# A change to a kernel

A Trainium2 kernel in raw Bass. Each change is traced through the code before it is run; then its result is given, and at the end why.

## The inputs

From the reference program:

~~~python
D_MODEL = 2048
BATCH = 1
SEQ = 256
DEPTH = 2
MEM_LEN = 256
HEAD_DIM = 128
MIX_W = D_MODEL
MEM_HEADS = 4
MEM_W = MEM_HEADS * HEAD_DIM
POOL_W = MIX_W - MEM_W
POOL_WINDOWS = (2, 4, 8, 16)
POOL_GROUPS = len(POOL_WINDOWS)
POOL_GC = POOL_W // POOL_GROUPS
NSA_W = MIX_W - MEM_W
NSA_HEADS = NSA_W // HEAD_DIM
NSA_KV_HEADS = 4
NSA_GROUP = NSA_HEADS // NSA_KV_HEADS
NSA_KV_W = NSA_KV_HEADS * HEAD_DIM
CMP_LEN = 32
CMP_STRIDE = 16
CMP_HID = 256
SEL_LEN = 64
SEL_TOPK = 16
WINDOW = 512
Q_CHUNK = 32
ROT_DIM = HEAD_DIM // 4
ROPE_THETA = 500000.0
NORM_EPS = 1e-6
FORCE_SCORE = 1e4
NEG_INF = -1e30
DEPTH_2 = 1
CHUNK = 64
Q_BLOCK = 128
HEAD_DIM_2 = 64
N_HEADS_DIFF = D_MODEL // (4 * HEAD_DIM_2)
N_HEADS_SB = D_MODEL // (4 * HEAD_DIM_2)
N_HEADS_CH = D_MODEL // (4 * HEAD_DIM_2)
DIFF_WIDTH = N_HEADS_DIFF * 2 * HEAD_DIM_2
SB_WIDTH = N_HEADS_SB * HEAD_DIM_2
CH_WIDTH = N_HEADS_CH * HEAD_DIM_2
MIX_WIDTH = DIFF_WIDTH + SB_WIDTH + CH_WIDTH
LEFT_CHUNKS = 8
def setup_inputs(seed=0):
    out = dict(first_inputs(seed))
    for name, value in second_inputs(seed + 1).items():
        if name != "x":
            out[name + "_2"] = value
    return out
def setup_inputs(seed=0):
    import zlib
    import numpy as np
    out = dict(_drawn_inputs(seed))
    spreads = {}
    factors = {'mem_norm_g': 8.0,
     'kv_norm_g': 5.76,
     'lambda_q2_2': 8.0,
     'lambda_k2_2': 7.136,
     'diff_subln_2': 2.77,
     'sb_norm_2': 2.828,
     'ch_norm_2': 2.772,
     'conv_b_2': 7.008,
     'cmp_pe': 5.885,
     'lambda_q1_2': 64.0,
     'lambda_k1_2': 8.0,
     'ffn_norm_2': 3.381}
    for name, (base, spread) in spreads.items():
        noise = np.random.default_rng([zlib.crc32(name.encode()), seed]).standard_normal(out[name].shape)
        drawn = base * np.exp(spread * noise) if base else spread * noise
        out[name] = jnp.asarray(drawn.astype(out[name].dtype))
    for name, factor in factors.items():
        out[name] = (out[name] * factor).astype(out[name].dtype)
    return out
~~~

## The kernel

This version passes the check below. Parts that the changes do not touch are left out, as marked.

~~~python
from contextlib import ExitStack
import math
import numpy as np
import concourse.bass as bass
from concourse import mybir
F32 = mybir.dt.float32
F32R = mybir.dt.float32r
I32 = mybir.dt.int32
BF16 = mybir.dt.bfloat16
ALU = mybir.AluOpType
ACT = mybir.ActivationFunctionType
AX = mybir.AxisListType
D = 2048
T = 256
# ... lines 15 to 17 left out
NR = 3
UWP = UW + 64
SHIFT = 8
# ... lines 21 to 48 left out
def constants():
# ... lines 50 to 74 left out
    half = 16
    inv = np.power(np.float32(500000.0), -np.arange(half, dtype=np.float32) * np.float32(2.0) / np.float32(32)).astype(np.float32)
    put("inv", np.concatenate([inv, inv])[:, None])
    put("sgn", np.where(a < 16, -1.0, 1.0)[:, None])
    return c
EPV = (1e-6, 1e-5, 1e-12)
SCALE = float(np.float32(128 ** -0.5))
# ... lines 82 to 88 stand in the diff
MPIECE = [(0, 0), (256, 128), (128, 256), (384, 384)]
NORM = {n: i for i, n in enumerate(("mem_c", "x_c", "kv", "kv_c", "eff", "eff_c", "eff_a", "ffn"))}
HEAD = {"mem0": 0, "nsa": 4, "mem1": 16}
YAT = {"mem0": 0, "pool": 4, "nsa": 16, "mem1": 28, "ch": 32, "sb": 36, "diff": 40}
ZAT = {t: i for i, t in enumerate([("zm", 0, j) for j in range(4)] + [("z", j) for j in range(12)]
                                  + [("zq", j) for j in range(12)] + [("zm", 1, j) for j in range(4)])}
def mem_piece(j):
    return [f"l_mem{n}" for n, (a, b) in enumerate(MEMP) if a <= j < b][0]
# ... lines 97 to 99 left out
    for _ in range(2):
# ... lines 101 to 114 left out
    def wait_ge(self, name, value):
        if self.met.get(name, 0) < value:
            self.e.wait_ge(self.sems[name], value)
            self.met[name] = value
# ... lines 119 to 133 left out
    for _ in range(n):
        yield
    yield from steps
class Plan:
    def __init__(self, A):
        self.A = A
        self.units, self.end, self.bank, self.out, self.half, self.zb = [], {}, {}, {}, {}, []
# ... lines 141 to 143 left out
    def unit(self, ap, n, shift=0):
        self.units.append((ap, n, shift))
    def take(self, tile):
        self.bank[tile] = ("g", self.takes % 2)
        self.takes += 1
    def close(self, tile, by="out"):
        self.end[tile] = len(self.units)
# ... lines 151 to 192 left out
    def down(self, hv):
# ... lines 194 to 215 left out
def plan(A):
    P = Plan(A)
# ... lines 218 to 242 left out
    P.between = P.compress()
# ... lines 244 to 251 left out
    for _ in P.between:
# ... lines 253 to 277 left out
    for hv in range(2):
        first = 22 * hv
        if hv == 0:
            P.group([(n, j) for j in range(2) for n in ("wg", "wu")], "gu")
            first = 2
# ... lines 283 to 287 left out
class Memory:
    def __init__(self, nc, ctx):
        def alloc(stack, name, shape, dt=F32):
            return stack.enter_context(nc.sbuf_tensor("s_" + name, shape, dt))
        def fix(name, shape, dt=F32):
            return alloc(ctx, name, shape, dt)
        self.ST = fix("stage", [128, NS, UW])
# ... lines 295 to 297 left out
        self.WH, self.WL = self.W[:, :, 0, :], self.W[:, :, 1, :]
        self.X = fix("x", [128, KT, T])
# ... lines 300 to 311 left out
        self.EPS = fix("eps", [128, 4])
# ... lines 313 to 322 left out
        self.PSS = ctx.enter_context(nc.psum_tensor("pss", [128, 2, 512], F32))
        self.PST = ctx.enter_context(nc.psum_tensor("pst", [128, 2, 512], F32))
        self.PSO = [ctx.enter_context(nc.psum_tensor(f"pso{i}", [128, 512], F32)) for i in range(2)]
# ... lines 326 to 358 left out
        self.VCMP = alloc(l1, "vcmp", [128, 4, 128])
# ... lines 360 to 370 left out
        self.PCS = alloc(l1p, "pcs", [128, 2, 3, 4, 32])
# ... lines 372 to 397 left out
        ff = ExitStack()
        self.HID = alloc(ff, "hid", [128, 2, 22, T], F32R)
        self.GG = [alloc(ff, f"gg{i}", [128, T]) for i in range(2)]
        self.CV = [alloc(ff, f"cv{i}", [128, T]) for i in range(2)]
        self.UU = [alloc(ff, f"uu{i}", [128, T]) for i in range(2)]
        self.HH = [alloc(ff, f"hh{i}", [128, T]) for i in range(2)]
# ... lines 404 to 410 stand in the diff
        ff.close()
        all_.close()
    def con(self, n, w, rows=128):
# ... lines 414 to 422 left out
    def weights(self, c, part, n, shift):
        if n == KT * 36:
            return self.gate_weights(c % NR)[:, :, 36 * part:36 * part + 36]
        return self.W[:, c % NR, part, shift:shift + n]
    def staged(self, c, n):
        s = self.ST[:, c % NS, 0:n]
        return s.rearrange("p (k c) -> p k c", k=KT) if n == KT * 36 else s
    def hid(self, part):
        return self.HT[:, part, :, :].rearrange("p a (h n) -> p a h n", h=4)[:, :, :, 0:16]
    def product(self, bank):
# ... lines 433 to 438 stand in the diff
    return slice(512 * n, 512 * n + 512)
def both(R):
    return lambda k: (R[:, 0, k, :], R[:, :, k, :], R[:, 1, k, :])
def tensor_program(e, S, P, M):
    w, side, done = Waits(e, S), Side(), [0]
    held = {}
    ident, ones = M.con("ident", 128), M.ONE[:, :]
    def vacant(*banks):
        for b in banks:
            if b in held:
                w.wait_ge(*held[b])
    def unit():
        done[0] += 1
        side.tick()
    def three(o, wh, wl, x, first, last):
        xh, xl = x
        e.matmul(o, wh, xh, start=first, stop=False)
        e.matmul(o, wh, xl, start=False, stop=False)
        return e.matmul(o, wl, xh, start=False, stop=last)
    def ready(name, base=0):
        return lambda k: w.wait_ge(name + "l", base + k + 1)
    def b_unit(o, nk, k0, first, last, x, ready, mw=128):
        c = done[0]
        r = c % NR
        if c:
            w.wait_ge("wl", c + 1)
        for kk in range(nk):
            ws = slice(kk * mw, kk * mw + mw)
            ready(k0 + kk)
            xh, xx, _ = x(k0 + kk)
            begin, end = first and kk == 0, last and kk == nk - 1
            e.matmul(o, M.WH[:, r, ws], xx, start=begin, stop=False)
            m = e.matmul(o[:, T:2 * T], M.WL[:, r, ws], xh, start=False, stop=end)
        m.then_inc(S["units"], 1)
    def tile(t, x, ready, sizes=(8, 8), k0=0, mw=128):
        bank = P.bank[t]
        vacant(bank)
        held[bank] = P.out[t]
        k = k0
        for n, nk in enumerate(sizes):
            b_unit(M.product(bank)[0:mw, :], nk, k, n == 0, n == len(sizes) - 1, x, ready, mw)
            k += nk
# ... lines 481 to 495 stand in the diff
            for k, p, n in steps:
                ws = slice(128 * n, 128 * n + 128)
                if k == 0:
                    vacant(P.bank[tiles[p]])
                    held[P.bank[tiles[p]]] = P.out[tiles[p]]
                if u in (0, 6, 7) or p == 0:
# ... lines 502 to 512 stand in the diff
                hook()
            unit()
    def pair(t, x, ready):
        banks = [P.bank[t, i] for i in range(2)]
        vacant(banks[0])
        for u in range(8):
            c = done[0]
            r = c % NR
            w.wait_ge("wl", c + 1)
            steps = [(kk, i) for i in range(2) for kk in range(2)] if u in (0, 7) else [(kk, i) for kk in range(2) for i in range(2)]
            for n, (kk, i) in enumerate(steps):
# ... lines 524 to 527 left out
                xh, _, xl = x(k)
                ts, ws = slice(128 * i, 128 * i + 128), slice(SHIFT + 512 * kk, SHIFT + 512 * kk + 512)
# ... lines 530 to 533 left out
                if u == 7 and n == 1:
                    m.then_inc(S["half"], 1)
# ... lines 536 to 539 left out
    def residual(name, x, ready, order=(0, 1), early=4, sizes=(8, 8)):
# ... lines 541 to 546 left out
    def down(hv):
        x, there = both(M.HID), ready("hid", 22 * hv)
        def products(n, u, r, steps):
            for kk, t in steps:
                k = 2 * u + kk
                there(k)
                xh, _, xl = x(k)
                ts, ws = slice(128 * t, 128 * t + 128), slice(SHIFT + 512 * kk, SHIFT + 512 * kk + 512)
                o = down_bank(M, n, t)
                e.matmul(o, xh[:, ts], M.WH[:, r, ws], start=(k == 0), stop=False)
                e.matmul(o, xh[:, ts], M.WL[:, r, ws], start=False, stop=False)
                m = e.matmul(o, xl[:, ts], M.WH[:, r, ws], start=False, stop=(k == 21))
# ... lines 559 to 564 stand in the diff
                held["st"[n % 2], t] = ("added", 2 * (4 * hv + n) + t + 1)
            apart = 8 if hv and n == 3 else 11
            for u in range(apart):
                w.wait_ge("wl", done[0] + 1)
                products(n, u, done[0] % NR, [(kk, t) for kk in range(2) for t in range(2)]).then_inc(S["units"], 1)
                unit()
            c = done[0]
# ... lines 572 to 580 stand in the diff
                for _ in range(4):
                    yield
                vacant(("t", t))
                w.wait_ge(*P.out["wo2", 4 * q + 3])
                for j in range(4):
                    m = e.transpose(M.PST[:, t, 128 * j:128 * j + 128], M.X[:, 4 * q + j, 128 * t:128 * t + 128], ident)
                m.then_inc(S["flip"], 1)
                held["t", t] = ("flat", 2 * q + t + 1)
# ... lines 589 to 610 left out
    def token_rows(n, ticks):
        for _ in range(ticks):
# ... lines 613 to 615 left out
        w.wait_ge("eps", 5)
# ... lines 617 to 621 left out
    def lam():
        for _ in range(14):
# ... lines 624 to 626 left out
        e.matmul(M.PSO[0][:, 0:2], ones[0:64, :], M.LAM[:, 4:6], start=True, stop=True).then_inc(S["lam_mm"], 1)
# ... lines 628 to 641 left out
        for _ in range(4):
# ... lines 643 to 654 left out
    def pool_group(g):
        for i in range(3):
            tile(("z", 3 * g + i), H0, ready("h0"))
        for a, nt in ((0, 2), (2, 1)):
# ... lines 659 to 662 left out
            for i in range(a, a + nt):
                bank = ("t", 0) if i == 2 else ("o", i)
                o = M.PST[:, 0, 0:T] if i == 2 else M.PSO[i][:, 0:T]
                vacant(bank)
                for k in range(3):
                    ws = slice(((i - a) * 3 + k) * 128, ((i - a) * 3 + k + 1) * 128)
# ... lines 669 to 679 left out
    def compress():
        for v in range(2):
# ... lines 682 to 684 left out
            for m in range(8):
# ... lines 686 to 690 left out
                for i in range(4):
                    ws = slice(i * 256, i * 256 + 256)
# ... lines 693 to 713 left out
            for k in range(2):
                ws = slice(k * 128, k * 128 + 128)
# ... lines 716 to 727 left out
    def gate_tile():
        bank = P.bank["gate"]
        vacant(bank)
        held[bank] = P.out["gate"]
# ... lines 732 to 748 left out
        for _ in range(8):
# ... lines 750 to 785 left out
        for _ in range(4):
# ... lines 787 to 827 left out
        for _ in range(5 if p == 3 else 4):
# ... lines 829 to 865 left out
        for _ in range(7):
# ... lines 867 to 893 left out
    def diff_head(h):
# ... lines 895 to 907 left out
        for _ in range(5):
# ... lines 909 to 920 left out
        vacant(("o", n % 2))
        ob, vs = M.PSO[n % 2], slice(h * 128, h * 128 + 128)
        e.matmul(ob[:, 0:T], M.VA[:, 0, vs], M.PT2[:, 0:256], start=True, stop=False)
        e.matmul(ob[:, 128:T], M.VA[:, 1, vs], M.PT2[:, 256:384], start=False, stop=True).then_inc(S["l2_o"], 1)
        held["o", n % 2] = ("y_w", YAT["diff"] + h + 1)
        yield
# ... lines 927 to 932 stand in the diff
    side.start(token_rows("x_c", 13))
    group([("mk", 1, j) for j in range(4)], Y, ready("m1"))
# ... lines 935 to 1013 left out
    for hv in range(2):
        first = 22 * hv
        if hv == 0:
            group([(n, j) for j in range(2) for n in ("wg", "wu")], Y, ready("hf"), ffn_hook)
            side.start(flips())
            first = 2
# ... lines 1020 to 1024 left out
def scalar_program(e, S, P, M):
    w, side, done = Waits(e, S), Side(), [0]
    def split():
        c = done[0]
        if c >= NTOT:
            return
        done[0] += 1
        _, n, shift = P.units[c]
        w.wait_ge(f"st{c % NS}", 16 * (c // NS + 1))
        if c >= NR:
            w.wait_ge("units", c - NR + 1)
        e.activation(M.weights(c, 0, n, shift), M.staged(c, n), ACT.Copy).then_inc(S["wh"], 1)
    def nxt(n=1):
        for _ in range(n):
# ... lines 1039 to 1042 left out
    def high(R, j, src, gain, name):
        e.activation(R[:, 0, j, :], src, ACT.Copy, scale=gain).then_inc(S[name + "h"], 1)
    def rsqrt(n, dst, src, eps):
        i = NORM[n]
        w.wait_ge("nr_mm", i + 1)
        e.activation(dst, src, ACT.Ln, scale=1.0 / D, bias=M.EPS[:, eps:eps + 1]).then_inc(S["nr_act"], 1)
        w.wait_ge("nr_act", 2 * i + 1)
        e.activation(dst, dst, ACT.Exp, scale=-0.5).then_inc(S["nr_act"], 1)
# ... lines 1051 to 1054 left out
    def v_tile(t, dst, rc):
        w.wait_ge("units", P.end[t, 1])
        e.activation(dst, M.product(P.bank[t, 1])[:, :], ACT.Copy, scale=M.RC[rc][:, 1:2]).then_inc(S["out_act"], 1)
# ... lines 1058 to 1062 left out
    def put_y(y, R, j):
        w.wait_ge("y_w", y + 1)
        e.activation(R[:, 0, j, :], M.YT[y % 2][:, :], ACT.Copy).then_inc(S["y_hi"], 1)
    def silu(*t):
        i = ZAT[t]
        yield
        w.wait_ge(*P.out[t])
        if i >= 2:
            w.wait_ge("z_d", i - 1)
# ... lines 1072 to 1081 stand in the diff
    def mem1():
        for j in range(KT):
            high(M.RY, j, M.MEM[:, j, :], M.vec("mg1", j), "m1")
            yield
    def token_norm(n, rc, ticks):
        i = NORM[n]
        for _ in range(ticks):
# ... lines 1089 to 1099 left out
        w.wait_ge("eps", 5)
        w.wait_ge("csm", i + 1)
        e.activation(M.RC[rc][:, :], M.CSM[:, i, :], ACT.Ln, scale=1.0 / D, bias=M.EPS[:, 0:1]).then_inc(S["nr_act"], 1)
        w.wait_ge("nr_act", 2 * i + 1)
        e.activation(M.RC[rc][:, :], M.RC[rc][:, :], ACT.Exp, scale=-0.5).then_inc(S["nr_act"], 1)
        for _ in range(4):
            yield
        w.wait_ge("nr_mm", i + 1)
        e.activation(M.RB[i][:, :], M.PSO[i % 2][:, 0:T], ACT.Copy).then_inc(S["nr_rb"], 1)
    def x_high():
        w.wait_ge("units", P.end[("mv", 0), 1])
# ... lines 1111 to 1114 left out
    def setup():
        for _ in range(6):
# ... lines 1117 to 1119 left out
        for _ in range(6):
# ... lines 1121 to 1127 left out
        e.activation(M.LV[:, 0:2], M.PSO[0][:, 0:2], ACT.Exp).then_inc(S["lam_act"], 1)
    def mem_head(l, j):
# ... lines 1130 to 1137 left out
        for i in range(2):
            x = e.activation(src[:, i * T:i * T + T], M.PSS[:, j % 2, i * T:i * T + T], ACT.Exp,
                             bias=sv[:, 4 + i:5 + i], accum_out=sv[:, 8 + i:9 + i])
        x.then_inc(S["at_ex"], 1)
        for _ in range(3):
# ... lines 1143 to 1146 left out
        e.activation(pt[j % 2][:, 0:512], M.PST[:, 0, :], ACT.Copy).then_inc(S["at_pt"], 1)
# ... lines 1148 to 1249 left out
        for _ in range(3):
# ... lines 1251 to 1254 left out
        for _ in range(3):
# ... lines 1256 to 1281 left out
        e.activation(r, r, ACT.Exp, scale=-0.5).then_inc(S["hn_act"], 1)
# ... lines 1283 to 1291 left out
        for _ in range(4 if p == 3 else 3):
# ... lines 1293 to 1305 left out
    def sb_pair(p):
# ... lines 1307 to 1325 left out
        e.activation(M.CU[:, 0, :, :], sc[:, :, :], ACT.Copy).then_inc(S["sb_act"], 1)
# ... lines 1327 to 1329 left out
        e.activation(s2[:, :, :], s2[:, :, :], ACT.Exp).then_inc(S["sb_exp"], 1)
# ... lines 1331 to 1338 left out
    def diff_head(h):
# ... lines 1340 to 1350 left out
        for _ in range(4):
# ... lines 1352 to 1354 left out
        e.activation(M.PT2[:, 0:384], M.PST[:, 0, 0:384], ACT.Copy).then_inc(S["l2_pt"], 1)
# ... lines 1356 to 1365 left out
    def hidden(j):
        i, hv = j % 22, j // 22
# ... lines 1368 to 1371 left out
        e.activation(M.CV[j % 2][:, :], M.GG[j % 2][:, :], ACT.Identity, scale=M.vec("cw2", j), bias=M.vec("cb", j)).then_inc(S["ff_c"], 1)
# ... lines 1373 to 1379 left out
        w.wait_ge("units", P.end["wo2", KT - 1] if hv == 0 else P.end["wd", 0, 3])
        e.activation(M.HID[:, 0, i, :], M.HH[j % 2][:, :], ACT.Copy).then_inc(S["hidh"], 1)
    def flips():
        for q in range(4):
            for t in range(2):
# ... lines 1385 to 1387 left out
                e.activation(M.OT[:, t, block(q)], M.PST[:, t, :], ACT.Copy).then_inc(S["flat"], 1)
    def square_out(n, t):
        w.wait_ge("added", 2 * (4 + n) + t + 1)
# ... lines 1391 to 1396 stand in the diff
            square_out(n, t)
    def scale_out(n, t):
        w.wait_ge("xg", 2 * n + t + 1)
        src = M.OT[:, t, block(n)]
        e.activation(src, src, ACT.Copy, scale=M.FR[:, t:t + 1]).then_inc(S["f_act"], 1)
# ... lines 1402 to 1410 left out
    for half, name in enumerate(("st_a", "st0")):
        ws = slice(512 * half, 512 * half + 512)
        e.dma_start(M.ST[:, 0, ws], P.units[0][0][:, ws]).then_inc(S[name], 16)
# ... lines 1414 to 1425 stand in the diff
    side.start(token_norm("mem_c", 0, 9))
    for j in range(6, KT, 2):
        mem0(j)
# ... lines 1429 to 1451 left out
    def post_kv(j):
        w.wait_ge(*P.out["wo0", j])
        w.wait_ge("units", P.end["z", 11])
# ... lines 1455 to 1460 left out
    w.wait_ge("units", P.end["wo0", KT - 1])
# ... lines 1462 to 1487 left out
    def post_c(j):
        w.wait_ge(*P.out["wo1", j])
        w.wait_ge("gfa", 1)
        w.wait_ge("units", P.end["zm", 1, 3])
# ... lines 1492 to 1497 left out
        e.activation(M.PSQ[j % 2][:, :], M.X[:, j, :], ACT.Square).then_inc(S["sqp"], 1)
        e.activation(M.ZT[j % 2][:, :], M.X[:, j, :], ACT.Square, scale=M.vec("fing", j)).then_inc(S["sqg"], 1)
# ... lines 1500 to 1518 left out
    def post_f(j):
        w.wait_ge(*P.out["wo2", j])
        w.wait_ge("units", P.end["ka", 7])
        high(M.RY, j, M.X[:, j, :], M.vec("ffng", j), "hf")
    residual("wo2", post_f, early=12)
    for hv in range(2):
        first = 22 * hv
        if hv == 0:
# ... lines 1527 to 1533 left out
            first = 2
        for j in range(first, 22 * hv + 22):
# ... lines 1536 to 1538 left out
        for n in range(4):
            nxt(11)
            if hv and n == 0:
                tables()
# ... lines 1543 to 1558 stand in the diff
    if k < 12:
        return ("l2_o", 5 + (k - 4) // 2) if k % 2 else ("sb_lo", (k - 4) // 2 + 1)
    return "l2_tr", k - 12 + 5
def vector_program(e, S, P, M):
    w, side, done, chained = Waits(e, S), Side(), [0], [0]
    def split():
        c = done[0]
        if c >= NTOT:
            return
        done[0] += 1
        _, n, shift = P.units[c]
        w.wait_ge("wh", c + 1)
        e.tensor_tensor(M.weights(c, 1, n, shift), M.staged(c, n), M.weights(c, 0, n, shift), ALU.subtract).then_inc(S["wl"], 1)
    def nxt(n=1):
        for _ in range(n):
# ... lines 1574 to 1580 left out
    def low(R, j, src, gain, name):
        w.wait_ge(name + "h", j + 1)
        e.scalar_tensor_tensor(R[:, 1, j, :], src, gain, R[:, 0, j, :].bitcast(F32), ALU.mult, ALU.subtract).then_inc(S[name + "l"], 1)
    def refine(n, r, src, tmp, add):
        i = NORM[n]
        w.wait_ge("nr_act", 2 * i + 2)
        e.scalar_tensor_tensor(tmp, src, add, r, ALU.add, ALU.mult).then_inc(S["nr_dve"], 1)
        w.wait_ge("nr_dve", 3 * i + 1)
        e.scalar_tensor_tensor(tmp, tmp, -0.5 / D, r, ALU.mult, ALU.mult).then_inc(S["nr_dve"], 1)
        w.wait_ge("nr_dve", 3 * i + 2)
        e.scalar_tensor_tensor(r, tmp, 1.5, r, ALU.add, ALU.mult).then_inc(S["nr_dve"], 1)
# ... lines 1592 to 1597 left out
    def whole(t):
        w.wait_ge("units", P.end[t])
# ... lines 1600 to 1602 left out
    def scaled(t, dst, scale, rb, rows=128):
# ... lines 1604 to 1607 left out
        else:
            e.scalar_tensor_tensor(dst, dst, scale, M.RB[rb][0:rows, :], ALU.mult, ALU.mult).then_inc(S["out"], 1)
    def tiles(name, n, dst, scale, rb):
# ... lines 1611 to 1614 left out
    def v_pair(t, dst, rc, n, ahead=2):
        nxt(8 - ahead)
        normed(n)
        w.wait_ge("half", P.half[t])
        e.tensor_scalar(dst, M.product(P.bank[t, 0])[:, :], M.RC[rc][:, 0:1], None, ALU.mult).then_inc(S["out"], 1)
# ... lines 1620 to 1624 left out
    def silu(*t):
# ... lines 1626 to 1633 left out
        e.scalar_tensor_tensor(dst[:, :], M.ET[i % 2][:, :], 1.0, M.ZT[i % 2][:, :], ALU.add, ALU.mult).then_inc(S["z_d"], 1)
# ... lines 1635 to 1642 left out
    def mem0(j):
        low(M.RH, j, M.MEM[:, j, :], M.vec("mg0", j), "m0")
    def mem1():
# ... lines 1646 to 1655 stand in the diff
            yield
        w.wait_ge("sqt", 2 * i + 2)
        e.tensor_reduce(M.CSM[:, i, :], M.CSQ[:, i, :, :], AX.X, ALU.add).then_inc(S["csm"], 1)
        yield
        yield
        refine(n, M.RC[rc][:, :], M.CSM[:, i, :], M.CW[:, 0:2], EPV[0] * D)
# ... lines 1662 to 1670 left out
        for _ in range(5):
# ... lines 1672 to 1739 left out
        for _ in range(3):
# ... lines 1741 to 1769 left out
    def add(t, j):
# ... lines 1771 to 1800 left out
    def rope(r, x2, cos, sin, n, wd, rr, made, by="rp"):
# ... lines 1802 to 1807 left out
        e.tensor_tensor(rr, rr, sin.unsqueeze(1).broadcast_to([32, n, wd]), ALU.mult).then_inc(S[by + "_m"], 1)
        e.tensor_tensor(x2, x2, cos.unsqueeze(1).broadcast_to([32, n, wd]), ALU.mult).then_inc(S[by + "_m"], 1)
        yield
        w.wait_ge(by + "_m", 2 * r + 2)
        e.tensor_tensor(x2, x2, rr, ALU.add).then_inc(S[by + "_c"], 1)
# ... lines 1813 to 1823 left out
    def compress():
# ... lines 1825 to 1838 left out
        for v in range(2):
# ... lines 1840 to 1846 left out
            w.wait_ge("units", P.end["cw1", v])
            w.wait_ge("z_d", 16)
            e.tensor_reduce(M.ZT[v][:, :], M.PST[:, 0, :].rearrange("p (s t) -> p t s", s=2), AX.X, ALU.add).then_inc(S["hsum"], 1)
# ... lines 1850 to 1858 left out
            e.tensor_tensor(hs, M.PSS[:, 0, 0:128], he, ALU.mult).then_inc(S["hcs"], 1)
# ... lines 1860 to 1862 left out
            e.tensor_tensor(M.hid(1), hs.rearrange("p (a h n) -> p a h n", a=2, h=4), M.hid(0).bitcast(F32), ALU.subtract).then_inc(S["htl"], 1)
            yield
            if v == 0:
                zb(1, 1)
            w.wait_ge("units", P.end["cw2", v])
# ... lines 1868 to 1874 stand in the diff
                x.then_inc(S["cmp"], 1)
            split()
            if v == 0:
# ... lines 1878 to 1887 left out
    def cmp_softmax():
# ... lines 1889 to 1904 left out
        chain(e.tensor_reduce(st, cv[:, :, :, 0:15], AX.X, ALU.add))
# ... lines 1906 to 1908 left out
        w.wait_ge("gts", 1)
        chain(e.tensor_tensor(st, st, M.GT[:, :, 0:36:3], ALU.mult))
        for t in range(2):
# ... lines 1912 to 1918 stand in the diff
        x.then_inc(S["pcs"], 1)
    def nsa_head(h):
        n = HEAD["nsa"] + h
# ... lines 1922 to 1925 left out
        maxima(n, M.PSS, "at_mx")
# ... lines 1927 to 1933 left out
        for _ in range(4):
# ... lines 1935 to 1937 left out
        e.tensor_tensor(put(YAT["nsa"] + h), M.PSO[h % 2][:, 0:T], M.ZS1[h % 4][:, :], ALU.mult).then_inc(S["y_w"], 1)
    def eff_norms():
# ... lines 1940 to 1946 left out
        for j in range(KT):
            w.wait_ge("hcl", j + 1)
            e.scalar_tensor_tensor(M.X[:, j, :], M.X[:, j, :], M.vec("fing", j), M.RB[0][:, :], ALU.mult, ALU.mult).then_inc(S["x2"], 1)
            yield
    def finish_head(n, gain, const):
# ... lines 1952 to 1956 left out
        e.scalar_tensor_tensor(put(YAT["ch"] + n), M.PSO[n % 2][:, 0:T], gain, r, ALU.mult, ALU.mult).then_inc(S["y_w"], 1)
    def ch_pair(p):
# ... lines 1959 to 1965 left out
        e.tensor_tensor(sc[:, :, 128:384], M.PSS[:, :, 128:384], bt, ALU.add).then_inc(S["ch_bias"], 1)
# ... lines 1967 to 1973 left out
        for _ in range(7 if p == 3 else 6):
            yield
        finish_head(p, M.vec("chn", p), 1.0)
    def sb_pair(p):
# ... lines 1978 to 1985 left out
        e.tensor_tensor(s2[:, :, :], z, neg, ALU.add).then_inc(S["sb_neg"], 1)
        for _ in range(4):
# ... lines 1988 to 1990 left out
        e.scalar_tensor_tensor(sc[:, :, :], s2[:, :, :], 0.0, sc[:, :, :], ALU.max, ALU.add).then_inc(S["sb_max"], 1)
# ... lines 1992 to 1995 left out
        e.tensor_tensor(s2[:, :, :], s2[:, :, :], M.PST[:, :, 0:384], ALU.subtract).then_inc(S["sb_log"], 1)
        for _ in range(5):
# ... lines 1998 to 2020 left out
        for _ in range(4 if h == 7 else 6):
            yield
        finish_head(8 + h, M.vec("subln", 0), 1.0 - LAM0)
    def hidden(j):
# ... lines 2025 to 2028 left out
        e.scalar_tensor_tensor(cv[:, 1:T], gg[:, 0:T - 1], M.vec("cw1", j), cv[:, 1:T], ALU.mult, ALU.add).then_inc(S["ff_v"], 1)
        w.wait_ge("ff_v", 2 * j + 1)
        e.scalar_tensor_tensor(cv[:, 2:T], gg[:, 0:T - 2], M.vec("cw0", j), cv[:, 2:T], ALU.mult, ALU.add).then_inc(S["ff_v"], 1)
# ... lines 2032 to 2034 left out
        w.wait_ge(*P.out["wu", j])
        if j >= 2:
# ... lines 2037 to 2048 stand in the diff
    side.start(mem_norm())
    for j in range(6, KT, 2):
# ... lines 2051 to 2161 left out
        for c, (n, scale) in enumerate((("qa", 0.125), ("ka", None))):
# ... lines 2163 to 2166 left out
    def post_f(j):
        low(M.RY, j, M.X[:, j, :], M.vec("ffng", j), "hf")
# ... lines 2169 to 2171 left out
    def add_down(hv, n, t):
        w.wait_ge(*down_done(P, hv, n, t))
        if hv:
            w.wait_ge("added", 2 * n + t + 1)
        else:
# ... lines 2177 to 2200 stand in the diff
        scaled(("wg", j), M.GG[j % 2][:, :], None, 0)
        side.start(hidden(j))
    def wu(j):
# ... lines 2204 to 2206 left out
    for hv in range(2):
        first = 22 * hv
        if hv == 0:
# ... lines 2210 to 2217 left out
            first = 2
        for j in range(first, 22 * hv + 22):
# ... lines 2220 to 2222 left out
            wu(j)
            nxt()
        for n in range(4):
# ... lines 2226 to 2235 stand in the diff
    def ticks(n):
        for _ in range(n):
            side.tick()
# ... lines 2239 to 2244 left out
    def square(acc, j, src, name):
# ... lines 2246 to 2253 left out
        e.tensor_tensor(acc, acc, b, ALU.add).then_inc(S[name], 1)
    def normalize(pieces, name):
        for ap, scale in pieces:
            x = e.tensor_scalar(ap, ap, scale, None, ALU.mult)
        x.then_inc(S[name], 1)
    def put_y(y, R, j):
        w.wait_ge("y_hi", y + 1)
        e.tensor_tensor(R[:, 1, j, :], M.YT[y % 2][:, :], R[:, 0, j, :].bitcast(F32), ALU.subtract).then_inc(S["y_lo"], 1)
# ... lines 2262 to 2269 left out
        for _ in range(4):
            yield
        put_y(YAT[f"mem{l}"] + j, (M.RY, M.RH)[l], 12 + j)
    def windows(g):
# ... lines 2274 to 2291 left out
        e.tensor_tensor(dst[:, :, :], dst[:, :, :], ub[:, :, :], ALU.subtract).then_inc(S["win"], 1)
    def rp_split(g):
        w.wait_ge("rph", g + 1)
        w.wait_ge("win", g + 1)
        e.tensor_tensor(M.RP[g % 2][:, 1, :, :], M.PP[(1, 0, 1, 0)[g]][:, :, :], M.RP[g % 2][:, 0, :, :].bitcast(F32), ALU.subtract).then_inc(S["rpl"], 1)
# ... lines 2297 to 2306 left out
        for _ in range(5):
# ... lines 2308 to 2310 left out
        for _ in range(5):
# ... lines 2312 to 2341 left out
        for _ in range(4 if p == 3 else 3):
            yield
        square_parts(p)
        for _ in range(4):
# ... lines 2346 to 2349 left out
        for _ in range(6):
# ... lines 2351 to 2353 left out
        for _ in range(3):
            yield
        square_parts(4 + p)
        for _ in range(4):
# ... lines 2358 to 2366 left out
        for _ in range(4):
            yield
        square_parts(8 + h)
        for _ in range(1 if h == 7 else 4):
            yield
        put_y(YAT["diff"] + h, M.RH, h)
    def hidden(j):
        i = j % 22
        for _ in range(5):
            yield
        w.wait_ge("hidh", j + 1)
        e.tensor_tensor(M.HID[:, 1, i, :], M.HH[j % 2][:, :], M.HID[:, 0, i, :].bitcast(F32), ALU.subtract).then_inc(S["hidl"], 1)
# ... lines 2379 to 2388 left out
    e.memset(M.ONE[:, :], 1.0).then_inc(S["eps"], 1)
    for i in range(3):
        e.memset(M.EPS[:, i:i + 1], EPV[i]).then_inc(S["eps"], 1)
    e.memset(M.OEPS[:, :], EPV[0]).then_inc(S["eps"], 1)
# ... lines 2393 to 2412 left out
    def post_kv(j):
        w.wait_ge(*P.out["wo0", j])
        square(M.ACC[0][:, :], j, M.X[:, j, :], "sqk")
    residual(post_kv)
    ticks(8)
    w.wait_ge("units", P.end["wo0", KT - 1])
# ... lines 2419 to 2425 stand in the diff
    ticks(24)
# ... lines 2427 to 2433 stand in the diff
        side.start(nsa_head(h))
    for j in range(4):
        ticks(2)
        side.start(mem_head(1, j))
    def post_c(j):
        for acc, src, made, name in ((M.ACC[0], M.PSQ, "sqp", "sqc1"), (M.ACC[1], M.ZT, "sqg", "sqc2")):
# ... lines 2440 to 2442 left out
            else:
                w.wait_ge(name, j)
                e.tensor_tensor(acc[:, :], acc[:, :], src[j % 2][:, :], ALU.add).then_inc(S[name], 1)
# ... lines 2446 to 2463 left out
    for hv in range(2):
        first = 22 * hv
        if hv == 0:
# ... lines 2467 to 2470 left out
            first = 2
        for j in range(first, 22 * hv + 22):
# ... lines 2473 to 2475 left out
        for n in range(4):
            ticks(11)
            if hv and n < 3:
                for t in range(2):
                    w.wait_ge("sqx", 2 * n + t + 1)
# ... lines 2481 to 2486 stand in the diff
    def weights():
        c = issued[0]
        if c >= NTOT:
            return
        issued[0] += 1
        ap, n, _ = P.units[c]
        if c >= NS:
            w.wait_ge("wl", c - NS + 1)
        e.dma_start(M.ST[:, c % NS, 0:n], ap).then_inc(S[f"st{c % NS}"], 16)
    def memory(n):
        a, b = MEMP[n]
        e.dma_start(M.MEM[:, a:b, :], A["mem"][:, a:b, :]).then_inc(S[f"l_mem{n}"], 16)
    def weight_units(n):
# ... lines 2500 to 2515 stand in the diff
    weight_units(2)
    e.dma_start(M.PI[:, :], A["pos"]).then_inc(S["l_pos"], 16)
    e.dma_start(M.LAM[:, 0:4], A["lam"]).then_inc(S["l_lam"], 16)
    for g in range(4):
        e.dma_start(M.X[:, 4 * g:4 * g + 4, :], A["x"][:, 4 * g:4 * g + 4, :]).then_inc(S[f"l_x{g}"], 16)
        weight_units(2)
    w.wait_ge("sqt", 2)
    e.dma_start(M.TM[:, :, :], A["xt"]).then_inc(S["l_tm1"], 16)
    while issued[0] < P.end["wo1", KT - 1] + 9:
        weights()
# ... lines 2526 to 2529 left out
    while issued[0] < P.end["wo2", KT - 1] + 12:
        weights()
    w.wait_ge("units", P.end["wo2", KT - 1])
# ... lines 2533 to 2543 stand in the diff
        assert len(P.units) == NTOT, len(P.units)
        S = Sems(nc, ctx)
        M = Memory(nc, ctx)
        block = ctx.enter_context(nc.Block())
        @block.tensor
        def _(e):
            tensor_program(e, S, P, M)
        @block.scalar
# ... lines 2552 to 2637 left out
~~~

## The check

Each version is built for the chip and then run in the instruction-level simulator with its race detector on. The run must end, and the outputs must be finite and agree with the reference within bounds. A version can fail by a data race, a semaphore race, a deadlock, NaN or inf, wrong values, a read of memory that it has not written, or a refusal by the build. The simulator fills memory that was never written with NaN and refuses most reads of bytes that still belong to an earlier tile.

## Change 1, to the kernel above

~~~diff
--- before.py
+++ after.py
@@ -82,7 +82,7 @@
 LAM0 = 0.8 - 0.6 * math.exp(-0.3 * 0)
 BIG = 12582912.0
 TAU = 2 * math.pi
-MEMP = ((0, 1), (1, 2), (2, 4), (4, 8), (8, 12), (12, 16))
+MEMP = ((0, 1), (1, 2), (2, 4), (4, 6), (6, 8), (8, 12), (12, 16))
 HALVES = [(i + 16) % 32 for i in range(32)]
 CSEG = [(0, 128), (128, 384)]
 CPIECE = [(0, 0), (128, 128), (256, 256)]
@@ -404,7 +404,8 @@
         self.OT = alloc(ff, "ot", [128, 2, D])
         self.FG = alloc(ff, "fg", [128, D])
         self.JK = [alloc(ff, f"jk{i}", [128, 512]) for i in range(2)]
-        self.SS = alloc(ff, "ss", [128, 2, 4])
+        self.SS = alloc(ff, "ss", [128, 2, 5])
+        self.FB = alloc(ff, "fb", [128, 2])
         self.FS = alloc(ff, "fs", [128, 2])
         self.FR = alloc(ff, "fr", [128, 2])
         self.FW = alloc(ff, "fw", [128, 2])
@@ -433,6 +434,8 @@
         return self.PSG[bank[1]] if bank[0] == "g" else self.PST[:, bank[1], :]
 def down_bank(M, n, t):
     return (M.PSS, M.PST)[n % 2][:, t, :]
+def last_bank(M):
+    return M.PSS[:, 0, 0:256]
 def down_done(P, hv, n, t):
     return ("units", P.end["wd", hv, n]) if t else ("down", 4 * hv + n + 1)
 def block(n):
@@ -481,15 +484,34 @@
             if n == len(sizes) - 1:
                 assert done[0] + 1 == P.end[t], t
             unit()
+    def first_unit(tiles, x, ready):
+        for t in tiles:
+            held[P.bank[t]] = P.out[t]
+        for k in range(2):
+            xh, xx, _ = x(k)
+            ready(k)
+            w.wait_ge(("wh_a", "wh")[k], 1)
+            for n in range(4):
+                ws = slice(512 * k + 128 * n, 512 * k + 128 * n + 128)
+                e.matmul(M.product(P.bank[tiles[n]])[:, :], M.WH[:, 0, ws], xx, start=k == 0, stop=False)
+            w.wait_ge(("wl_a", "wl")[k], 1)
+            for n in range(4):
+                ws = slice(512 * k + 128 * n, 512 * k + 128 * n + 128)
+                m = e.matmul(M.product(P.bank[tiles[n]])[:, T:2 * T], M.WL[:, 0, ws], xh, start=False, stop=False)
+        m.then_inc(S["units"], 1)
     def group(tiles, x, ready, hook=None):
         for u in range(8):
             c = done[0]
             r = c % NR
-            if c:
+            if c == 0:
+                first_unit(tiles, x, ready)
+                unit()
+                continue
+            if c > 1:
                 w.wait_ge("wl", c + 1)
             if u >= 6:
                 steps = [(12 + n % 4, 2 * u - 12 + n // 4, n) for n in range(8)]
-            elif u or not c:
+            elif u:
                 steps = [(2 * u + n // 4, n % 4, n) for n in range(8)]
             else:
                 steps = [(kk, p, 4 * kk + p) for p in (2, 3, 0, 1) for kk in range(2)]
@@ -502,11 +524,9 @@
                     ready(k)
                 o = M.product(P.bank[tiles[p]])
                 xh, xx, _ = x(k)
-                if c == 0:
-                    w.wait_ge("wh" if n >= 4 else "wh_a", 1)
+                if c == 1:
+                    w.wait_ge(*(("wl", 2) if n >= 4 else ("wl_a", 2)))
                 e.matmul(o[:, :], M.WH[:, r, ws], xx, start=k == 0, stop=False)
-                if c == 0:
-                    w.wait_ge("wl" if n >= 4 else "wl_a", 1)
                 m = e.matmul(o[:, T:2 * T], M.WL[:, r, ws], xh, start=False, stop=k == 15)
             m.then_inc(S["units"], 1)
             if hook is not None and u == 3:
@@ -559,6 +579,25 @@
                 if k == 21 and t == 0:
                     m.then_inc(S["down"], 1)
             return m
+        def last_columns(c):
+            for h in range(2):
+                if h:
+                    vacant(("s", 0))
+                o = last_bank(M) if h else down_bank(M, 3, 1)[:, 0:256]
+                for u in range(8, 11):
+                    r = (c + u - 8) % NR
+                    for kk in range(2):
+                        k = 2 * u + kk
+                        xh, _, xl = x(k)
+                        ws = slice(SHIFT + 512 * kk + 256 * h, SHIFT + 512 * kk + 256 * h + 256)
+                        e.matmul(o, xh[:, 128:256], M.WH[:, r, ws], start=h == 1 and k == 16, stop=False)
+                        e.matmul(o, xh[:, 128:256], M.WL[:, r, ws], start=False, stop=False)
+                        m = e.matmul(o, xl[:, 128:256], M.WH[:, r, ws], start=False, stop=k == 21)
+                    if h:
+                        m.then_inc(S["units"], 1)
+                        unit()
+                if not h:
+                    m.then_inc(S["down"], 1)
         for n in range(4):
             for t in range(2):
                 vacant(("st"[n % 2], t))
@@ -572,9 +611,8 @@
             for u in range(apart, 11):
                 w.wait_ge("wl", c + u - apart + 1)
                 products(n, u, (c + u - apart) % NR, [(0, 0), (1, 0)])
-            for u in range(apart, 11):
-                products(n, u, (c + u - apart) % NR, [(0, 1), (1, 1)]).then_inc(S["units"], 1)
-                unit()
+            if apart < 11:
+                last_columns(c)
     def flips():
         for q in range(4):
             for t in range(2):
@@ -927,6 +965,9 @@
         head_norm(n, M.ONR[:, :], 128)
     H, Y = both(M.RH), both(M.RY)
     H0 = H
+    w.wait_ge("eps", 1)
+    for n in range(11):
+        e.matmul(M.PSO[0][:, 0:128], ones, ones, start=True, stop=True)
     side.start(token_rows("mem_c", 15))
     group([("mk", 0, j) for j in range(4)], H, ready("m0"))
     pair(("mv", 0), H, ready("m0"))
@@ -1072,10 +1113,10 @@
         if i >= 16:
             w.wait_ge("htl", 2)
         e.activation(M.ET[i % 2][:, :], M.ZT[i % 2][:, :], ACT.Tanh).then_inc(S["z_t"], 1)
-    def first(half):
-        done[0], ws = 1, slice(512 * half, 512 * half + 512)
-        w.wait_ge(("st_a", "st0")[half], 16)
-        e.activation(M.WH[:, 0, ws], M.ST[:, 0, ws], ACT.Copy).then_inc(S[("wh_a", "wh")[half]], 1)
+    def first(c, half):
+        done[0], ws = c + 1, slice(512 * half, 512 * half + 512)
+        w.wait_ge((("st_a", "st0"), ("st_b", "st1"))[c][half], 16)
+        e.activation(M.WH[:, c, ws], M.ST[:, c, ws], ACT.Copy).then_inc(S[("wh_a", "wh")[half]], 1)
     def mem0(j):
         w.wait_ge(mem_piece(j), 16)
         high(M.RH, j, M.MEM[:, j, :], M.vec("mg0", j), "m0")
@@ -1391,6 +1432,18 @@
         if n:
             w.wait_ge("sqx", 2 * n + t - 1)
         e.activation(M.JK[t][:, :], M.OT[:, t, block(n)], ACT.Square, accum_out=M.SS[:, t, n:n + 1]).then_inc(S["sqx"], 1)
+    def square_last(h):
+        c = slice(1536 + 256 * h, 1792 + 256 * h)
+        w.wait_ge("added", 16 + h)
+        w.wait_ge("sqx", 6)
+        e.activation(M.JK[1][:, 256 * h:256 * h + 256], M.OT[:, 1, c], ACT.Square, accum_out=M.SS[:, 1, 3 + h:4 + h]).then_inc(S["sqx"], 1)
+    def root(t):
+        r = M.FR[:, t:t + 1]
+        w.wait_ge("f_dve", 6 * t + 3)
+        w.wait_ge("sqx", 7 + 2 * t)
+        e.activation(r, M.SS[:, t, 3 + t:4 + t], ACT.Ln, scale=1.0 / D, bias=M.FB[:, t:t + 1]).then_inc(S["f_act"], 1)
+        w.wait_ge("f_act", 4 * t + 1)
+        e.activation(r, r, ACT.Exp, scale=-0.5).then_inc(S["f_act"], 1)
     def squares(n):
         for t in range(2):
             yield
@@ -1414,12 +1467,13 @@
     tables()
     w.wait_ge("l_vec0", 16)
     mem0(0)
-    first(0)
+    first(0, 0)
     mem0(1)
-    first(1)
+    first(0, 1)
+    first(1, 0)
     mem0(2)
+    first(1, 1)
     mem0(3)
-    split()
     mem0(4)
     mem0(5)
     split()
@@ -1543,16 +1597,17 @@
             if hv and n < 3:
                 side.start(squares(n))
     side.drain()
-    for t in range(2):
-        square_out(3, t)
-        w.wait_ge("f_dve", 6 * t + 1)
-        r = M.FR[:, t:t + 1]
-        e.activation(r, M.FS[:, t:t + 1], ACT.Ln, scale=1.0 / D, bias=M.EPS[:, 0:1]).then_inc(S["f_act"], 1)
-        w.wait_ge("f_act", 4 * t + 1)
-        e.activation(r, r, ACT.Exp, scale=-0.5).then_inc(S["f_act"], 1)
-        w.wait_ge("f_dve", 6 * t + 4)
-        for n in range(2):
-            scale_out(n, t)
+    square_out(3, 0)
+    root(0)
+    square_last(0)
+    w.wait_ge("f_dve", 6)
+    scale_out(2, 0)
+    scale_out(1, 0)
+    square_last(1)
+    root(1)
+    w.wait_ge("f_dve", 13)
+    scale_out(2, 1)
+    scale_out(1, 1)
 def sc2_left(k):
     if k < 4:
         return "l2_tr", k + 1
@@ -1646,10 +1701,10 @@
         for j in range(KT):
             low(M.RY, j, M.MEM[:, j, :], M.vec("mg1", j), "m1")
             yield
-    def first(half):
-        done[0], ws = 1, slice(512 * half, 512 * half + 512)
-        w.wait_ge(("wh_a", "wh")[half], 1)
-        e.tensor_tensor(M.WL[:, 0, ws], M.ST[:, 0, ws], M.WH[:, 0, ws], ALU.subtract).then_inc(S[("wl_a", "wl")[half]], 1)
+    def first(c, half):
+        done[0], ws = c + 1, slice(512 * half, 512 * half + 512)
+        w.wait_ge(("wh_a", "wh")[half], c + 1)
+        e.tensor_tensor(M.WL[:, c, ws], M.ST[:, c, ws], M.WH[:, c, ws], ALU.subtract).then_inc(S[("wl_a", "wl")[half]], 1)
     def token_norm(n, rc, ticks):
         i = NORM[n]
         for _ in range(ticks):
@@ -1868,7 +1923,7 @@
             if v == 0:
                 e.tensor_copy(M.KCMP[:, :, :].rearrange("p h n -> p (h n)"), M.PSO[0][:, 0:128]).then_inc(S["cmp"], 1)
             else:
-                w.wait_ge("vz", 1)
+                w.wait_ge("zz", 5)
                 for g in range(4):
                     ps = slice(32 * g, 32 * g + 15)
                     x = e.tensor_copy(M.VCMP[ps, g, :], M.PSO[0][ps, 0:128])
@@ -1912,7 +1967,7 @@
             c01 = M.con("c01", 32)[:, t * 16:t * 16 + 15].unsqueeze(1).broadcast_to([128, 12, 15])
             chain(e.tensor_tensor(cv[:, t, :, 0:15], cv[:, t, :, 0:15], c01, ALU.mult))
         link()
-        w.wait_ge("pz", 1)
+        w.wait_ge("zz", 6)
         for t in range(2):
             for r in range(3):
                 x = e.tensor_tensor(M.PCS[:, t, r, :, 0:15], cv[:, t, r:12:3, 0:15], st[:, t, r:12:3].unsqueeze(2).broadcast_to([128, 4, 15]), ALU.mult)
@@ -2037,12 +2092,13 @@
             w.wait_ge("hidl", j - 1)
         e.tensor_tensor(M.HH[j % 2][:, :], M.UU[j % 2][:, :], cv[:, :], ALU.mult).then_inc(S["ff_h"], 1)
     mem0(0)
-    first(0)
+    first(0, 0)
     mem0(1)
-    first(1)
+    first(0, 1)
+    first(1, 0)
     mem0(2)
+    first(1, 1)
     mem0(3)
-    split()
     mem0(4)
     mem0(5)
     split()
@@ -2177,24 +2233,50 @@
             w.wait_ge("flat", 2 * n + t + 1)
         x = M.OT[:, t, block(n)]
         e.tensor_tensor(x, down_bank(M, n, t), x, ALU.add).then_inc(S["added"], 1)
-    def finish(t):
-        w.wait_ge("sqx", 6 + t + 1)
-        e.tensor_reduce(M.FS[:, t:t + 1], M.SS[:, t, :], AX.X, ALU.add).then_inc(S["f_dve"], 1)
+    def add_last(h):
+        if h:
+            w.wait_ge("units", P.end["wd", 1, 3])
+            w.wait_ge("added", 16)
+            x, o = M.OT[:, 1, 1792:2048], last_bank(M)
+        else:
+            w.wait_ge("down", 9)
+            w.wait_ge("added", 8)
+            x, o = M.OT[:, 1, 1536:2048], down_bank(M, 3, 1)
+        e.tensor_tensor(x, o, x, ALU.add).then_inc(S["added"], 1)
+    def before_last(t):
+        s = M.FS[:, t:t + 1]
+        w.wait_ge("sqx", 5 + 3 * t)
+        e.tensor_reduce(s, M.SS[:, t, 0:3 + t], AX.X, ALU.add).then_inc(S["f_dve"], 1)
+        w.wait_ge("f_dve", 6 * t + 1)
+        e.tensor_scalar(s, s, EPV[0] * D, None, ALU.add).then_inc(S["f_dve"], 1)
+        w.wait_ge("f_dve", 6 * t + 2)
+        e.tensor_scalar(M.FB[:, t:t + 1], s, 1.0 / D, None, ALU.mult).then_inc(S["f_dve"], 1)
+    def refine_last(t):
         s, r, v = M.FS[:, t:t + 1], M.FR[:, t:t + 1], M.FW[:, t:t + 1]
         w.wait_ge("f_act", 4 * t + 2)
-        w.wait_ge("f_dve", 6 * t + 1)
-        e.scalar_tensor_tensor(v, s, EPV[0] * D, r, ALU.add, ALU.mult).then_inc(S["f_dve"], 1)
-        w.wait_ge("f_dve", 6 * t + 2)
+        e.scalar_tensor_tensor(v, M.SS[:, t, 3 + t:4 + t], s, r, ALU.add, ALU.mult).then_inc(S["f_dve"], 1)
+        w.wait_ge("f_dve", 7 * t + 4)
         e.scalar_tensor_tensor(v, v, -0.5 / D, r, ALU.mult, ALU.mult).then_inc(S["f_dve"], 1)
-        w.wait_ge("f_dve", 6 * t + 3)
+        w.wait_ge("f_dve", 7 * t + 5)
         e.scalar_tensor_tensor(r, v, 1.5, r, ALU.add, ALU.mult).then_inc(S["f_dve"], 1)
-        w.wait_ge("f_dve", 6 * t + 4)
+        w.wait_ge("f_dve", 7 * t + 6)
         w.wait_ge("l_con3", 32)
-        x = M.OT[:, t, block(3)]
-        e.scalar_tensor_tensor(x, x, r, M.FG[:, block(3)], ALU.mult, ALU.mult).then_inc(S["f_dve"], 1)
-        w.wait_ge("xg", 4 + t + 1)
-        x = M.OT[:, t, block(2)]
-        e.tensor_scalar(x, x, r, None, ALU.mult).then_inc(S["f_dve"], 1)
+    def scale_last(t, a, b):
+        x = M.OT[:, t, a:b]
+        return e.scalar_tensor_tensor(x, x, M.FR[:, t:t + 1], M.FG[:, a:b], ALU.mult, ALU.mult).then_inc(S["f_dve"], 1)
+    def finish():
+        add_last(0)
+        refine_last(0)
+        before_last(1)
+        add_last(1)
+        scale_last(0, 1536, 2048)
+        refine_last(1)
+        scale_last(1, 1792, 2048)
+        w.wait_ge("xg", 7)
+        x = M.OT[:, 1, 1536:1792]
+        e.tensor_scalar(x, x, M.FR[:, 1:2], None, ALU.mult).then_inc(S["f_dve"], 1)
+        x = M.OT[:, 1, 0:512]
+        e.tensor_scalar(x, x, M.FR[:, 1:2], None, ALU.mult).then_inc(S["f_dve"], 1)
     def wg(j):
         if j >= 2:
             w.wait_ge("ff_v", 2 * j - 2)
@@ -2226,10 +2308,13 @@
             nxt(11)
             if hv and n == 3:
                 side.drain()
-            for t in range(2):
-                add_down(hv, n, t)
-                if hv and n == 3:
-                    finish(t)
+            if hv and n == 3:
+                before_last(0)
+                add_down(hv, n, 0)
+                finish()
+            else:
+                for t in range(2):
+                    add_down(hv, n, t)
 def pool_program(e, S, P, M):
     w, side, chained = Waits(e, S), Side(), [0]
     tick = side.tick
@@ -2419,7 +2504,7 @@
     for i in range(3):
         e.memset(M.ZB[i][:, :, :].bitcast(F32), 0.0).then_inc(S["zz"], 1)
     e.memset(M.HT[:, :, :, :].bitcast(F32), 0.0).then_inc(S["zz"], 1)
-    e.memset(M.VCMP[:, :, :], 0.0).then_inc(S["vz"], 1)
+    e.memset(M.VCMP[:, :, :], 0.0).then_inc(S["zz"], 1)
     ticks(8)
     ticks(32)
     side.drain()
@@ -2427,7 +2512,7 @@
     tick()
     ticks(4)
     w.wait_ge("cmp", 2)
-    e.memset(M.PCS[:, :, :, :, :], 0.0).then_inc(S["pz"], 1)
+    e.memset(M.PCS[:, :, :, :, :], 0.0).then_inc(S["zz"], 1)
     ticks(4)
     for h in range(12):
         ticks(2)
@@ -2481,6 +2566,13 @@
                     w.wait_ge("l_con3", 32)
                     x = M.OT[:, t, block(n)]
                     e.tensor_tensor(x, x, M.FG[:, block(n)], ALU.mult).then_inc(S["xg"], 1)
+    w.wait_ge("f_dve", 6)
+    w.wait_ge("xg", 1)
+    x = M.OT[:, 0, block(0)]
+    e.tensor_scalar(x, x, M.FR[:, 0:1], None, ALU.mult).then_inc(S["f_pool"], 1)
+    w.wait_ge("sqx", 8)
+    x = M.OT[:, 1, 1536:1792]
+    e.tensor_tensor(x, x, M.FG[:, 1536:1792], ALU.mult).then_inc(S["xg"], 1)
     side.drain()
 def sync_program(e, S, P, M, A, out):
     w, issued = Waits(e, S), [1]
@@ -2500,16 +2592,23 @@
         for _ in range(n):
             weights()
     e.dma_start(M.V[:, 0:16], A["vec"][:, 0:16]).then_inc(S["l_vec0"], 16)
-    for n in range(3):
-        memory(n)
+    memory(0)
+    memory(1)
+    for half, name in enumerate(("st_b", "st1")):
+        ws = slice(512 * half, 512 * half + 512)
+        e.dma_start(M.ST[:, 1, ws], P.units[1][0][:, ws]).then_inc(S[name], 16)
+        issued[0] = 2
+    memory(2)
     weights()
     memory(3)
     weights()
     memory(4)
+    memory(5)
     weights()
-    memory(5)
+    memory(6)
+    weights()
     e.dma_start(M.V[:, 16:NVEC], A["vec"][:, 16:NVEC]).then_inc(S["l_vec"], 16)
-    weight_units(4)
+    weight_units(2)
     e.dma_start(M.C[:, :], A["con"]).then_inc(S["l_con"], 16)
     weights()
     e.dma_start(M.TM[:, :, :], A["memt"]).then_inc(S["l_tm0"], 16)
@@ -2533,11 +2632,21 @@
     e.dma_start(M.FG[:, :], A["fg"]).then_inc(S["l_con3"], 16)
     while issued[0] < NTOT:
         weights()
-    for t in range(2):
-        for n, name, i in ((3, "f_dve", 6 * t + 5), (0, "f_act", 4 * t + 3), (2, "f_dve", 6 * t + 6), (1, "f_act", 4 * t + 4)):
-            w.wait_ge(name, i)
-            e.dma_start(out[t, :, block(n)], M.OT[:, t, block(n)]).then_inc(S["stored"], 16)
-    w.wait_ge("stored", 128)
+    def store(t, a, b):
+        e.dma_start(out[t, :, a:b], M.OT[:, t, a:b]).then_inc(S["stored"], 16)
+    w.wait_ge("f_act", 3)
+    w.wait_ge("f_dve", 10)
+    store(0, 1024, 2048)
+    w.wait_ge("f_act", 4)
+    w.wait_ge("f_pool", 1)
+    store(0, 0, 1024)
+    w.wait_ge("f_act", 7)
+    w.wait_ge("f_dve", 15)
+    store(1, 1024, 2048)
+    w.wait_ge("f_act", 8)
+    w.wait_ge("f_dve", 16)
+    store(1, 0, 1024)
+    w.wait_ge("stored", 64)
 def program(nc, A, out):
     with ExitStack() as ctx:
         P = plan(A)
~~~

### Trace

**1. Hunks in order.**
- MEMP: six pieces become seven, (4,8) split into (4,6) and (6,8); adds semaphore `l_mem6`.
- Memory: `SS` grows to [128,2,5], new `FB` [128,2].
- `last_bank` = `PSS[:, 0, 0:256]`.
- PE: `first_unit` for unit 0, and half waits for unit 1.
- PE: `last_columns` replaces the t=1 tail of the last down product.
- PE: 11 warm-up matmuls into `PSO[0]`.
- ACT, DVE: `first(c, half)` for units 0 and 1.
- ACT: `square_last`, `root`, new ending.
- DVE: `vz`→`zz` 5, `pz`→`zz` 6; new `add_last`, `before_last`, `refine_last`, `finish`.
- Pool: `zz` increments, plus two trailing ops (`f_pool`, `xg`).
- Sync: unit 1 in two halves (`st_b`, `st1`); four stores, `stored` 64.

**2. Memory pieces.** `mem_piece(j)` searches MEMP: j=4,5 give `l_mem3`, 6,7 give `l_mem4`, 8–11 `l_mem5`, 12–15 `l_mem6`. Sync issues `memory(0)` to `memory(6)`, so every piece is loaded.

**3. Unit 1 in halves.** Sync starts with `issued=[1]`, issues both halves into `ST[:,1]`, sets `issued[0]=2`. Then units 2,3,4,5 come singly and 6,7 by `weight_units(2)`: with unit 1 the same seven units as before. ACT: `first(1,0)` waits `st_b` 16 and raises `wh_a` to 2; `first(1,1)` waits `st1` 16 and raises `wh` to 2, `done`=2. DVE waits `c+1`=2 on each and raises `wl_a`, `wl` to 2. The removed `split()` was the one that handled unit 1, so counts agree. Slot 1's next user c=1+NS waits `st1` for 32 = 16+16. Its DMA waits `wl` ≥ 2; both halves' subtracts precede that on DVE's FIFO, and each subtract waited for ACT's copy.

Could sync block before a piece that ACT needs? NS is in left-out lines. If NS were 3, unit 4 would wait `wl` 2, which needs MEM columns 0–2; unit 5 would wait `wl` 3, which needs columns up to 5, in piece 3. Both are issued earlier. A larger NS waits for less.

**4. PE start.** Warm-up reads `ones` after `eps` ≥ 1; the first `eps` increment is on the memset of `M.ONE`. All `eps` increments printed come from Pool in order. `PSO[0]` is not read on the warm-up's account; later PE writes to it follow on the same queue, where matmuls complete in program order.

`first_unit`: k=0 waits `m0l` 1, `wh_a` 1, four matmuls with start, then `wl_a` 1 and four into columns T:2T. k=1 waits `m0l` 2, `wh` 1, `wl` 1. Each bank sees start once, first, so the later matmuls add. `held` is set for all four; nothing was held before. `units` goes to 1 and `unit()` runs once.

u=1, c=1: n=0..3 wait `wl_a` 2, n=4..7 wait `wl` 2. Is `WH` covered without a `wh` wait? DVE's subtract waited `wh_a`/`wh` 2, so yes. From c=2 the plain `wl` c+1 wait resumes. For later groups at u=0, the `elif u` branch falls to the same special step list as before.

**5. `zz`.** Printed Pool increments: three ZB, one HT (4), VCMP (5), PCS (6), in one engine's order. DVE needs 5 before VCMP and 6 before PCS. PCS's memset waits `cmp` 2, raised in `compress`, before `cmp_softmax` waits. No other incrementer of `zz` is printed. The lines between are partly left out.

**6. Last down product on PE.** hv=1, n=3, apart=8. u=0..7 accumulate k=0..15 of t=0 and t=1 in PST banks 0 and 1. Then t=0 for u=8..10; k=21 raises `down` to 8. `last_columns` h=0 adds k=16..21 to `PST[:,1,0:256]`, `down` 9. h=1 waits `held["s",0]` = `added` 2·6+0+1=13, then starts at k=16 in `PSS[:,0,0:256]`.

Is the sum whole? Columns 256–511 hold k 0–15 in PST and k 16–21 in PSS. `add_last(0)` adds all 512 PST columns to OT 1536:2048; `add_last(1)` adds PSS to 1792:2048. That is complete. While DVE reads PST bank 1 after `down` 9, PE writes PSS bank 0: different banks. On the hardware the columns left without stop are no novelty in meaning: the Trainium skill's PSUM page says `last_mm` has no observable effect on hardware and that hardware allows a synchronised mid-group read. Weight slots: units 8..10 sit in three slots, NR=3, and `units` rises only in h=1 after the last read.

**7. `added`, `sqx`.** hv=0 gives `added` 1–8, hv=1 n=0..2 gives 9–14, then (3,0) 15, `add_last(0)` 16, `add_last(1)` 17. `sqx`: 1–6, then `square_out(3,0)` 7, `square_last(0)` 8 (waits 16), `square_last(1)` 9 (waits 17). `before_last(0)` waits 5: SS[0] columns 0–2 present. `before_last(1)` waits 8: SS[1] columns 0–3 present; column 4 comes with 9, and `root(1)` waits 9.

**8. `f_dve`.** before_last(0): 1,2,3. refine_last(0): 4,5,6 with waits 4,5,6. before_last(1): 7,8,9; its waits 7 and 8 match 6t+1, 6t+2. scale_last(0): 10. refine_last(1): 11,12,13, waits 7t+4=11, 12, 13. scale_last(1): 14; then 15, 16. `root` waits 3 and 9. The change from 6t to 7t accounts for the inserted scale_last(0). `f_act`: 1,2 | 3,4 | 5,6 | 7,8, waits 4t+1 and 4t+2 match.

Value: FS = sum+eps·D, FB = FS/D, Ln(SS/D+FB), v=(SS+FS)·r. This is the mean square plus eps, as before.

**9. Cross-engine hazards on OT.** Pool multiplies OT[1,1536:1792] by FG after `sqx` 8, hence after ACT's square read it; `add_last(1)` touches only 1792 on. DVE multiplies it by FR after `xg` 7. OT[1,0:512] needs `xg` 2, implied by 7. scale_last(1) follows `f_act` 6, which follows `sqx` 9. Pool's OT[0,0:512] follows `f_dve` 6, where FR[0] is final. ACT's scaling waits 6 and 13.

Stores: (0,1024:2048) after `f_act` 3 and `f_dve` 10; (0,0:1024) after `f_act` 4 and `f_pool` 1; (1,1024:2048) after `f_act` 7 and `f_dve` 15; (1,0:1024) after 8 and 16. Four stores give 64.

**10. Deadlock in the tail.** DVE: sqx 5 → down 8 → down 9 → f_act 2 → sqx 8 → units end → f_act 6 → xg 7. ACT: added 15, f_dve 3, added 16, f_dve 6, added 17, f_dve 9, f_dve 13. Each awaited increment sits earlier than the waiter's own dependents. Pool needs f_dve 6 then sqx 8, both ahead of DVE's xg 7 wait. PE needs only added 13. No cycle.

**11. Space and semaphores.** SS and FB add tens of bytes per partition; the total cannot be formed. Semaphores: `st_b`, `l_mem6`, `f_pool` in, `vz`, `pz` out, net one more; the total count is in left-out lines. FB is written by DVE before ACT reads it.

**12. Forecast.** No fault follows from the printed lines. The riskiest new access is PE's reuse of PSS bank 0 for half the last columns, closed by `vacant(("s", 0))` waiting for `added` 13 and by `add_last(1)` waiting for the final `units`. The remaining doubt is one extra semaphore and unseen `zz` users. A pass is expected.

Verdict before the run: it passes the check (chance of passing: 85 in 100).

### Result

The version passed the check. It also gave the right result on a Trainium2 chip.

## Why change 1 passed

A near version deadlocked:

~~~text
DeadlockException: Deadlock detected!
simulate(): machine quiescent with 12 timeline(s) still parked — deadlock:
  Core 0: DVE waits for an instruction of its own.
  Core 0: DVE is stuck at I-19870 (TensorScalarPtr, kernel.py:2266): q_f_dve (Sem234) is 9 and must be >= 10. DVE I-19870 (TensorScalarPtr, kernel.py:2266) would add 1, but DVE is stuck at it; 6 more instructions would add to it.
[cut]
~~~

From that version to this one:

~~~diff
--- before.py
+++ after.py
@@ -2270,5 +2270,4 @@
         before_last(1)
         add_last(1)
-        w.wait_ge("f_dve", 10)
         scale_last(0, 1536, 2048)
         refine_last(1)
~~~

The tight place is DVE's own `f_dve` chain in `finish`. `before_last(0)` raises it to 3, `refine_last(0)` to 6 and `before_last(1)` to 9. `scale_last(0, 1536, 2048)` is itself the tenth increment. What it needs, the final `FR[0]`, is already covered: after its last write of `FR[0]`, `refine_last(0)` has `w.wait_ge("f_dve", 7 * t + 6)`, which is 6 for t=0, and then `w.wait_ge("l_con3", 32)` for `FG`. Its input columns are covered by `f_act` 2, because `root(0)` waits for `sqx` 7.

The near version put `w.wait_ge("f_dve", 10)` in front of `scale_last(0, 1536, 2048)`. The message shows the rule: `f_dve` stood at 9, and the only instruction that could make it 10 was the one holding the wait. The six more it mentions are increments 11 to 16, later on the same in-order engine.

Without that line, `scale_last(0)` gives 10. `refine_last(1)` then produces 11, 12 and 13, each awaited through `7 * t + 4`, `+ 5` and `+ 6`. ACT's `w.wait_ge("f_dve", 13)` and the stores' waits for 10, 15 and 16 meet the same count. The rule, that a wait must not need an increment at or behind itself on its own queue, comes from the message and the code's order. The near version was not run on a chip.

The trace in hindsight. Step 8 decided it: it recounted `f_dve` as 1 to 16 with `scale_last(0)` at 10, and step 10 put the cross-engine waits in order.

Step 10 is false in "PE needs only added 13". In that last product PE also waits for `added` 11 and 12 on the two PST banks, and for `wl` on every unit, the last three at `c + u - apart + 1`. All of these can be met without the tail, so its conclusion stands.

Steps 3, 5, 11 and 12 leaned on left-out lines: the value of NS, other users of `zz`, the space total and the semaphore count. The pass in the simulator settles that these did not break the build or the run; the right result on the chip was observed separately.

To carry over. When instructions that increment a semaphore are reordered on one in-order engine, recount each wait on that semaphore and check that its value is reached by increments issued before the waiting instruction, not by that instruction itself.
